# Reordering the hand-over from routing to the expert passes: the pass-table semaphores, where the pick is transposed, and the three-part bf16 split of the rows shared between ScalarE and VectorE

A Trainium2 kernel in raw Bass, reviewed for correctness before it was run.

## The reference

~~~python
import jax, jax.numpy as jnp
from jax import lax
import numpy as np
D_MODEL = 1024
BATCH = 1
SEQ = 256
DEPTH = 1
DEC_BATCH = 1
DEC_SEQ = 32
PAST_LEN = 256
CHUNK = 64
Q_BLOCK = 128
ATT_WIDTH = D_MODEL // 2
HEAD_DIM = 64
N_HEADS = ATT_WIDTH // HEAD_DIM
IDX_HEADS = 8
IDX_DIM = 64
TOPK_MAX = 256
POOL_WIDTH = D_MODEL - ATT_WIDTH
POOL_WINDOWS = (2, 4, 8, 16)
POOL_GROUPS = 4
POOL_GROUP_WIDTH = POOL_WIDTH // POOL_GROUPS
POOL_PAST = 15
N_EXPERTS = 32
TOP_K = 4
D_FF = D_MODEL
SWIGLU_LIMIT = 7.0
SWIGLU_ALPHA = 1.702
LN_EPS = 1e-5
DEEPNORM_ALPHA = (2 * DEPTH) ** 0.25
DEEPNORM_BETA = (8 * DEPTH) ** -0.25
Q_OFF = 0
K_OFF = Q_OFF + N_HEADS * HEAD_DIM
V_OFF = K_OFF + HEAD_DIM
QI_OFF = V_OFF + HEAD_DIM
KI_OFF = QI_OFF + IDX_HEADS * IDX_DIM
WI_OFF = KI_OFF + IDX_DIM
U_OFF = WI_OFF + IDX_HEADS
IN_COLS = U_OFF + POOL_WIDTH
kernel_name = "hymba_dsa_pool_moe_deepnorm_stream"
def _layer_norm(x, g, b):
    xf = x.astype(jnp.float32)
    mu = jnp.mean(xf, axis=-1, keepdims=True)
    xc = xf - mu
    var = jnp.mean(xc * xc, axis=-1, keepdims=True)
    y = xc * lax.rsqrt(var + LN_EPS)
    return (y * g.astype(jnp.float32) + b.astype(jnp.float32)).astype(x.dtype)
def _split_proj(h, w_in):
    B, T, _ = h.shape
    p = h @ w_in
    q = p[..., Q_OFF:K_OFF].reshape(B, T, N_HEADS, HEAD_DIM)
    k = p[..., K_OFF:V_OFF]
    v = p[..., V_OFF:QI_OFF]
    qi = p[..., QI_OFF:KI_OFF].reshape(B, T, IDX_HEADS, IDX_DIM)
    ki = p[..., KI_OFF:WI_OFF]
    wi = p[..., WI_OFF:U_OFF]
    u = p[..., U_OFF:IN_COLS]
    return q, k, v, qi, ki, wi, u
def _dsa_attend(q, wi, qi, q_pos, k_all, v_all, ki_all, k_pos, topk):
    idx_logits = jnp.einsum('bqhd,bld->bqhl', qi, ki_all).astype(jnp.float32) * (IDX_DIM ** -0.5)
    idx_w = wi.astype(jnp.float32) * (IDX_HEADS ** -0.5)
    score = jnp.einsum('bqh,bqhl->bql', idx_w, jax.nn.relu(idx_logits))
    visible = (k_pos[None, :] // CHUNK) <= (q_pos[:, None] // CHUNK)
    score = jnp.where(visible[None], score, -jnp.inf)
    _, sel = lax.top_k(score, topk)
    gather = jax.vmap(lambda rows, ids: rows[ids])
    k_sel = gather(k_all, sel)
    v_sel = gather(v_all, sel)
    sel_ok = (k_pos[sel] // CHUNK) <= (q_pos[None, :, None] // CHUNK)
    logits = jnp.einsum('bqhd,bqjd->bqhj', q, k_sel).astype(jnp.float32) * (HEAD_DIM ** -0.5)
    logits = jnp.where(sel_ok[:, :, None, :], logits, -jnp.inf)
    probs = jax.nn.softmax(logits, axis=-1).astype(v_sel.dtype)
    out = jnp.einsum('bqhj,bqjd->bqhd', probs, v_sel)
    return out.reshape(out.shape[0], out.shape[1], N_HEADS * HEAD_DIM)
def _dsa_prompt(q, wi, qi, k, v, ki, topk):
    B, S = q.shape[0], q.shape[1]
    nb = S // Q_BLOCK
    pos = jnp.arange(S, dtype=jnp.int32)
    def blocks(a):
        return jnp.moveaxis(a.reshape((B, nb, Q_BLOCK) + a.shape[2:]), 1, 0)
    def one_block(args):
        qb, wb, qib, pb = args
        return _dsa_attend(qb, wb, qib, pb, k, v, ki, pos, topk)
    out = lax.map(one_block, (blocks(q), blocks(wi), blocks(qi), pos.reshape(nb, Q_BLOCK)))
    return jnp.moveaxis(out, 0, 1).reshape(B, S, N_HEADS * HEAD_DIM)
def _pool_mix(u, prefix, pos, pool_w, pool_scale):
    B, T, C = u.shape
    P = prefix.shape[1]
    ext = jnp.concatenate([prefix, u], axis=1).astype(jnp.float32)
    cs = jnp.concatenate([jnp.zeros((B, 1, C), jnp.float32), jnp.cumsum(ext, axis=1)], axis=1)
    means = []
    for g, w in enumerate(POOL_WINDOWS):
        c0, c1 = g * POOL_GROUP_WIDTH, (g + 1) * POOL_GROUP_WIDTH
        wsum = cs[:, P + 1:P + 1 + T, c0:c1] - cs[:, P + 1 - w:P + 1 - w + T, c0:c1]
        count = jnp.minimum(w, pos + 1).astype(jnp.float32)
        means.append(wsum / count[None, :, None])
    diff = (jnp.concatenate(means, axis=-1) - u.astype(jnp.float32)).astype(u.dtype)
    diff = diff.reshape(B, T, POOL_GROUPS, POOL_GROUP_WIDTH)
    y = jnp.einsum('btgc,gcd->btgd', diff, pool_w).reshape(B, T, C)
    return y * pool_scale
def _moe(h, w_router, b_router, w1, b1, w2, b2):
    B, T, D = h.shape
    xt = h.reshape(B * T, D)
    logits = (xt @ w_router + b_router).astype(jnp.float32)
    top_val, top_idx = lax.top_k(logits, TOP_K)
    top_w = jax.nn.softmax(top_val, axis=-1)
    gates = jnp.einsum('nk,nke->ne', top_w, jax.nn.one_hot(top_idx, N_EXPERTS, dtype=jnp.float32)).astype(h.dtype)
    out = jnp.zeros_like(xt)
    for e in range(N_EXPERTS):
        gu = xt @ w1[e] + b1[e]
        gate = jnp.minimum(gu[:, :D_FF], SWIGLU_LIMIT)
        up = jnp.clip(gu[:, D_FF:], -SWIGLU_LIMIT, SWIGLU_LIMIT)
        act = (up + 1) * (gate * jax.nn.sigmoid(SWIGLU_ALPHA * gate))
        out = out + gates[:, e:e + 1] * (act @ w2[e] + b2[e])
    return out.reshape(B, T, D)
def _block_tail(h, att, pool, w_o, ln1_g, ln1_b, w_router, b_router, w1, b1, w2, b2, ln2_g, ln2_b):
    mix = jnp.concatenate([att, pool], axis=-1) @ w_o
    h1 = _layer_norm(DEEPNORM_ALPHA * h + mix, ln1_g, ln1_b)
    m = _moe(h1, w_router, b_router, w1, b1, w2, b2)
    return _layer_norm(DEEPNORM_ALPHA * h1 + m, ln2_g, ln2_b)
def setup_inputs(seed: int = 0) -> dict:
    key = jax.random.key(seed)
    ks = jax.random.split(key, 24)
    f32 = jnp.float32
    nrm = lambda k, shape: jax.random.normal(k, shape, f32)
    w_in = nrm(ks[7], (DEPTH, D_MODEL, IN_COLS)) * D_MODEL ** -0.5
    w_in = w_in.at[:, :, V_OFF:QI_OFF].multiply(DEEPNORM_BETA)
    return {
        'x_prompt': nrm(ks[0], (BATCH, SEQ, D_MODEL)),
        'x_sample': nrm(ks[1], (DEC_BATCH, DEC_SEQ, D_MODEL)),
        'cache_k': nrm(ks[2], (DEPTH, DEC_BATCH, PAST_LEN, HEAD_DIM)),
        'cache_v': nrm(ks[3], (DEPTH, DEC_BATCH, PAST_LEN, HEAD_DIM)),
        'cache_kidx': nrm(ks[4], (DEPTH, DEC_BATCH, PAST_LEN, IDX_DIM)),
        'state_pool': nrm(ks[5], (DEPTH, DEC_BATCH, POOL_PAST, POOL_WIDTH)),
        'ln0_g': 1.0 + 0.02 * nrm(ks[6], (D_MODEL,)),
        'ln0_b': 0.02 * nrm(ks[8], (D_MODEL,)),
        'w_in': w_in,
        'w_o': nrm(ks[9], (DEPTH, D_MODEL, D_MODEL)) * (D_MODEL ** -0.5) * DEEPNORM_BETA,
        'pool_w': nrm(ks[10], (DEPTH, POOL_GROUPS, POOL_GROUP_WIDTH, POOL_GROUP_WIDTH)) * POOL_GROUP_WIDTH ** -0.5,
        'pool_scale': 1.0 + 0.02 * nrm(ks[11], (DEPTH, POOL_WIDTH)),
        'ln1_g': 1.0 + 0.02 * nrm(ks[12], (DEPTH, D_MODEL)),
        'ln1_b': 0.02 * nrm(ks[13], (DEPTH, D_MODEL)),
        'w_router': nrm(ks[14], (DEPTH, D_MODEL, N_EXPERTS)) * D_MODEL ** -0.5,
        'b_router': 0.01 * nrm(ks[15], (DEPTH, N_EXPERTS)),
        'w1': nrm(ks[16], (DEPTH, N_EXPERTS, D_MODEL, 2 * D_FF)) * D_MODEL ** -0.5,
        'b1': 0.01 * nrm(ks[17], (DEPTH, N_EXPERTS, 2 * D_FF)),
        'w2': nrm(ks[18], (DEPTH, N_EXPERTS, D_FF, D_MODEL)) * (D_FF ** -0.5) * DEEPNORM_BETA,
        'b2': 0.01 * nrm(ks[19], (DEPTH, N_EXPERTS, D_MODEL)),
        'ln2_g': 1.0 + 0.02 * nrm(ks[20], (DEPTH, D_MODEL)),
        'ln2_b': 0.02 * nrm(ks[21], (DEPTH, D_MODEL)),
    }
def reference(x_prompt, x_sample, cache_k, cache_v, cache_kidx, state_pool, ln0_g, ln0_b, w_in, w_o,
              pool_w, pool_scale, ln1_g, ln1_b, w_router, b_router, w1, b1, w2, b2, ln2_g, ln2_b):
    hp = _layer_norm(x_prompt, ln0_g, ln0_b)
    hs = _layer_norm(x_sample, ln0_g, ln0_b)
    Bp, S = hp.shape[0], hp.shape[1]
    T = hs.shape[1]
    L_past = cache_k.shape[2]
    topk_p = min(TOPK_MAX, S // 4)
    topk_s = min(TOPK_MAX, (L_past + T) // 4)
    pos_p = jnp.arange(S, dtype=jnp.int32)
    pos_s = L_past + jnp.arange(T, dtype=jnp.int32)
    pos_all = jnp.arange(L_past + T, dtype=jnp.int32)
    kp_l, vp_l, kip_l, pp_l, ks_l, vs_l, kis_l, ps_l = [], [], [], [], [], [], [], []
    for l in range(DEPTH):
        tail = (w_o[l], ln1_g[l], ln1_b[l], w_router[l], b_router[l], w1[l], b1[l], w2[l], b2[l], ln2_g[l], ln2_b[l])
        qp, kp, vp, qip, kip, wip, up = _split_proj(hp, w_in[l])
        att_p = _dsa_prompt(qp, wip, qip, kp, vp, kip, topk_p)
        zero_prefix = jnp.zeros((Bp, POOL_PAST, POOL_WIDTH), up.dtype)
        pool_p = _pool_mix(up, zero_prefix, pos_p, pool_w[l], pool_scale[l])
        kp_l.append(kp)
        vp_l.append(vp)
        kip_l.append(kip)
        pp_l.append(jnp.concatenate([zero_prefix, up], axis=1)[:, -POOL_PAST:])
        hp = _block_tail(hp, att_p, pool_p, *tail)
        qs, kn, vn, qis, kin, wis, us = _split_proj(hs, w_in[l])
        k_all = jnp.concatenate([cache_k[l], kn], axis=1)
        v_all = jnp.concatenate([cache_v[l], vn], axis=1)
        ki_all = jnp.concatenate([cache_kidx[l], kin], axis=1)
        att_s = _dsa_attend(qs, wis, qis, pos_s, k_all, v_all, ki_all, pos_all, topk_s)
        pool_s = _pool_mix(us, state_pool[l], pos_s, pool_w[l], pool_scale[l])
        ks_l.append(kn)
        vs_l.append(vn)
        kis_l.append(kin)
        ps_l.append(jnp.concatenate([state_pool[l], us], axis=1)[:, -POOL_PAST:])
        hs = _block_tail(hs, att_s, pool_s, *tail)
    return (hp, hs, jnp.stack(kp_l), jnp.stack(vp_l), jnp.stack(kip_l), jnp.stack(pp_l),
            jnp.stack(ks_l), jnp.stack(vs_l), jnp.stack(kis_l), jnp.stack(ps_l))
_drawn_inputs = setup_inputs
def setup_inputs(seed=0):
    import zlib
    import numpy as np
    out = dict(_drawn_inputs(seed))
    spreads = {}
    factors = {'pool_scale': 3.45,
     'b_router': 3.426,
     'b1': 8.0,
     'b2': 8.0,
     'ln2_g': 2.946,
     'ln2_b': 2.749}
    for name, (base, spread) in spreads.items():
        noise = np.random.default_rng([zlib.crc32(name.encode()), seed]).standard_normal(out[name].shape)
        drawn = base * np.exp(spread * noise) if base else spread * noise
        out[name] = __import__('jax').numpy.asarray(drawn.astype(out[name].dtype))
    for name, factor in factors.items():
        out[name] = (out[name] * factor).astype(out[name].dtype)
    return out
~~~

## The kernel before

This version passed the check below.

Parts that the change does not touch are left out, as marked.

~~~python
from contextlib import ExitStack
import concourse.bass as bass
from concourse import mybir
F32 = mybir.dt.float32
F32R = mybir.dt.float32r
BF16 = mybir.dt.bfloat16
I32 = mybir.dt.int32
ALU = mybir.AluOpType
ACT = mybir.ActivationFunctionType
AX = mybir.AxisListType.X
P = 128
CHUNK = 64
HEAD_DIM = 64
N_HEADS = 8
POOL_PAST = 15
WINDOWS = (2, 4, 8, 16)
TOP_K = 4
LIMIT = 7.0
SWIGLU_ALPHA = 1.702
LN_EPS = 1e-5
RESIDUAL = 2.0 ** 0.25
HIDDEN_KEY = -1.0e30
TAKEN = -3.0e38
BLK = 64
def encoder_kernel(nc, ins, outs):
# ... lines 26 to 29 left out
    S, D = x_prompt.shape[1:]
    TS = x_sample.shape[1]
    PAST = cache_k.shape[2]
    NE = w_router.shape[2]
    F = w2.shape[2]
    IN = w_in.shape[2]
    KT = D // P
    TOK = S + TS
    NT = 3
    TOKP = NT * P
# ... lines 40 to 42 left out
    K_OFF = N_HEADS * HEAD_DIM
    QI_OFF = K_OFF + 2 * HEAD_DIM
    KI_OFF = QI_OFF + N_HEADS * HEAD_DIM
    U_OFF = KI_OFF + HEAD_DIM + N_HEADS
    KW = HEAD_DIM + N_HEADS
    LAST_BLK = -(-TOK // BLK)
    MAXP = NE + TOK * TOP_K // BLK
    SLOT = 2 * 2 * F
    NSLOT = 6
    FIRST_WIDE = 9
    NARROW_END = 3
    UW = POOL_PAST + S + POOL_PAST + TS
    U_S = POOL_PAST + S
    with ExitStack() as ctx:
        def sb(name, shape, dt=F32):
            return ctx.enter_context(nc.sbuf_tensor(name, shape, dt))
        def sem(name):
            return ctx.enter_context(nc.semaphore(name))
# ... lines 61 to 118 left out
        BP = KT * D + NT * D
# ... lines 120 to 168 left out
        ps = ctx.enter_context(nc.psum_tensor("ps", [P, 8, 512], F32))
# ... lines 170 to 233 left out
        share_done = sem("share_done")
        share_sb = sem("share_sb")
        pv_ps = sem("pv_ps")
        att_ready = sem("att_ready")
        wo_ps = sem("wo_ps")
        h1T_ps = sem("h1T_ps")
        h1T_sb = sem("h1T_sb")
        router_ps = sem("router_ps")
        top_ready = sem("top_ready")
        top_exp = sem("top_exp")
        gates_ready = sem("gates_ready")
        prefix_ps = sem("prefix_ps")
        pass_cols_ready = sem("pass_cols_ready")
        pass_rows = sem("pass_rows")
        passes_ready = sem("passes_ready")
        acc_init = sem("acc_init")
        slot_free = [sem(f"slot_free{s}") for s in range(NSLOT)]
        sel_ready = sem("sel_ready")
        pick_first = sem("pick_first")
        x_first = sem("x_first")
        x_first_sb = sem("x_first_sb")
        pick_ready = sem("pick_ready")
        split_ready = sem("split_ready")
        gate_split = sem("gate_split")
        x_rows = sem("x_rows")
        gx_ready = sem("gx_ready")
        x_gathered = sem("x_gathered")
        xT_ready = sem("xT_ready")
        gate_ready = sem("gate_ready")
        sig_ready = sem("sig_ready")
        up_ready = sem("up_ready")
# ... lines 265 to 269 left out
        y_ready = sem("y_ready")
        giveT_done = sem("giveT_done")
        giveT_ready = sem("giveT_ready")
        comb_done = [sem(f"comb_done{t}") for t in range(NT)]
        acc_done = [sem(f"acc_done{t}") for t in range(NT)]
        last_give = sem("last_give")
        y_act = sem("y_act")
        y_dve = sem("y_dve")
        sum_ps = [sem(f"sum_ps{t}") for t in range(NT)]
        centred = sem("centred")
        half_gate = sem("half_gate")
        half_sig = sem("half_sig")
        half_up = sem("half_up")
        half_prod = sem("half_prod")
        half_h = sem("half_h")
        half_turned = sem("half_turned")
        half_hT = sem("half_hT")
        scaled = sem("scaled")
        def col(e):
            return slice(e, e + 1) if isinstance(e, int) else bass.ds(e, 1)
        def expert_of(engine, p):
            return engine.value_load(passes[0:1, col(p)], min_val=0, max_val=NE - 1)
        def offset_of(engine, p):
            return engine.value_load(passes[0:1, col(p + MAXP)], min_val=0, max_val=(LAST_BLK - 1) * BLK)
        def narrow_from(engine):
            engine.wait_ge(passes_ready, 2)
            return engine.value_load(passes[0:1, 2 * MAXP:2 * MAXP + 1], min_val=NE - NARROW_END,
                                     max_val=MAXP - NARROW_END)
        def last_pass(engine):
            return narrow_from(engine) + (NARROW_END - 1)
        w1_v = w1[0].rearrange("e (h p c) n -> e h p (c n)", h=2, c=4)
        w2_v = w2[0].rearrange("e (p h c) n -> e h p (c n)", h=2, c=4)
        w2_whole = w2[0].rearrange("e (p q) n -> e p (q n)", q=KT)
        w1_t = ring[:, 0:4, :].rearrange("p s (k n) -> p (s k) n", k=2)
        w2_t = ring[:, 4:6, :].rearrange("p s (c n) -> p s c n", c=4)
        x_views = [x_prompt[0].rearrange("(t p) d -> p t d", p=P), x_sample[0]]
        order = [(KI_OFF, KW)] + [(QI_OFF + P * i, P) for i in range(4)] + [(K_OFF, P)] \
            + [(P * i, P) for i in range(4)] + [(U_OFF + P * i, P) for i in range(4)]
        chunk_of = [0] * 5 + [1] * 5 + [2] * 4
        chunks = [(QI_OFF, U_OFF), (0, QI_OFF), (U_OFF, IN)]
        w_in_sb, at = [], 0
# ... lines 311 to 314 left out
        def w1_part(e, s):
            return w1_v[e, s // 2, :, s % 2 * SLOT:(s % 2 + 1) * SLOT]
        def feature(k):
            return slice(k // 4 * 512 + k % 4, (k // 4 + 1) * 512, 4)
        def spot(k):
            return k % 4 * 2 + k // 4
        def quads(w, q):
            return w.rearrange("p (m c) -> p m c", c=4)[:, :, 2 * q:2 * q + 2]
        def proj_bank(i):
            return 4 + (i % 4 if i < 10 else i % 2)
        def share_ps(t):
            return ps[:, 6, 0:4 * tiles[t][1]]
# ... lines 327 to 330 left out
        def _(sp):
            for t in range(2):
                sp.dma_start(rows[:, t, :], x_views[0][:, t, :]).then_inc(x_in[t], 16)
            sp.wait_ge(zero_rows, 1)
            sp.dma_start(rows[0:TS, 2, :], x_views[1]).then_inc(x_in[2], 16)
            sp.dma_start(ln0T[:, 0, :], ln0_g.rearrange("(p j) -> p j", j=KT)).then_inc(ln0T_in, 16)
            sp.dma_start(ln0T[:, 1, :], ln0_b.rearrange("(p j) -> p j", j=KT)).then_inc(ln0T_in, 16)
# ... lines 338 to 357 left out
            sp.dma_start(pool_scale_sb[:, :], pool_scale[0].rearrange("(g p) -> p g", p=P),
                         allow_slow_non_contiguous=True).then_inc(small_in, 16)
            sp.dma_start(w_router_sb[:, :, :], w_router[0].rearrange("(p j) n -> p j n", j=KT)).then_inc(small_in, 16)
            sp.dma_start(b_router_sb[:, :], b_router[0].partition_broadcast(P)).then_inc(small_in, 16)
# ... lines 362 to 393 left out
            def load(p, e, s):
                src = w1_part(col(e), s) if s < 4 else w2_v[col(e), s - 4]
                sp.wait_ge(slot_free[s], p)
                sp.dma_start(ring[:, s, :], src.rearrange("e p n -> p (e n)")).then_inc(w_in_slot[s], 16)
            def load_pair(p, e, s):
                src = w1_v[col(e), s // 2] if s < 4 else w2_whole[col(e)]
                sp.wait_ge(slot_free[s], p)
                sp.wait_ge(slot_free[s + 1], p)
                sp.dma_start(ring[:, s:s + 2, :], src.rearrange("e p n -> p (e n)")).then_inc(w_in_slot[s], 16)
            narrow = narrow_from(sp)
# ... lines 404 to 419 left out
        def _(pool):
            nc.gpsimd.memset(rows[:, 2, :], 0.0).then_inc(zero_rows, 1)
            nc.gpsimd.memset(ident[:, :], 0.0).then_inc(ident0, 1)
            pool.wait_ge(ident0, 1)
# ... lines 424 to 440 left out
            nc.gpsimd.iota(iota_slot[:, :], [[1, LAST_BLK * BLK]], base=0, channel_multiplier=0,
                           allow_small_or_imprecise_dtypes=True).then_inc(const_ready, 1)
            nc.gpsimd.iota(pass_no[:, :], [[0, 1]], base=0, channel_multiplier=1,
                           allow_small_or_imprecise_dtypes=True)
            nc.gpsimd.iota(rcount[:, :, :], [[0, 4], [1, 16]], base=1, channel_multiplier=0,
                           allow_small_or_imprecise_dtypes=True).then_inc(const_ready, 1)
            nc.gpsimd.memset(uext[:, :, 0:POOL_PAST], 0.0).then_inc(const_ready, 1)
            nc.gpsimd.tensor_copy(head_of.rearrange("q (h d) -> q h d", h=N_HEADS),
# ... lines 449 to 473 left out
        def _(pe):
            mm = nc.tensor.matmul
            tr = nc.tensor.transpose
            def rows_to_tokT(ready):
                for t, (t0, n, _) in enumerate(tiles):
# ... lines 479 to 487 left out
                    if t == 2:
                        last.then_inc(ready, 1)
            def keep_warm(n, bank=7):
                for _ in range(n):
                    mm(ps[:, bank, 0:P], ident[:, :], ident[:, :], start=True, stop=True)
# ... lines 493 to 550 left out
            def logits_of(t):
                t0, n, nk = tiles[t]
                k0 = 0 if t < 2 else S
                for h in range(N_HEADS):
# ... lines 555 to 560 left out
                    mm(qk_bank(h)[0:n, 0:nk], qT[r, h // 2, t0:t0 + n], kT2[r, k0:k0 + nk],
                       start=True, stop=True).then_inc(qk_ps, 1)
            pe_groups = [0]
            def attend(t):
# ... lines 565 to 643 left out
            for g in range(4):
                if g >= 2:
                    pe.wait_ge(poolT_sb, g - 1)
                mm(ps[:, 4 + g % 2, 0:TOK], pool_w_sb[:, g, :], diffT[:, g, :],
                   start=True, stop=True).then_inc(poolmm_ps, 1)
            pe.wait_ge(poolT_sb, 4)
            mix(0, pool_ks, False, True)
# ... lines 651 to 682 left out
            rows_to_ps(2, (3,))
            keep_warm(4)
            pe.wait_ge(const_ready, 9)
            pe.wait_ge(gates_ready, 1)
# ... lines 687 to 691 left out
            route(2, 5).then_inc(router_ps, 1)
            keep_warm(3)
            pe.wait_ge(pick_first, 1)
            def gather_first(t, stop):
                for g in range(2):
                    last = mm(ps[g * BLK:(g + 1) * BLK, 2, :], pick0[:, t, 0, :], rows[:, t, g * 512:(g + 1) * 512],
                              start=(t == 0), stop=stop)
                return last
            gather_first(0, False)
            gather_first(1, False)
            pe.wait_ge(gates_ready, 2)
            for u in range(NT):
                mm(ps[:, 5, 0:NE], before[:, :] if u == 2 else ones_b[:, :], chosen_b[:, u, :],
                   start=(u == 0), stop=(u == 2))
            for u in range(NT):
                total = mm(ps[:, 5, NE:2 * NE], ones_b[:, :], chosen_b[:, u, :],
                           start=(u == 0), stop=(u == 2))
            total.then_inc(prefix_ps, 1)
            keep_warm(4)
            pe.wait_ge(pick_ready, 1)
            gather_first(2, True).then_inc(x_first, 1)
            def gather_rows(one, ready, want, done, e):
                pe.wait_ge(ready, want)
                for t in range(NT):
                    for part in range(3):
                        for g in range(2):
                            last = mm(ps[g * BLK:(g + 1) * BLK, 2, :], one[:, t, 0, :],
                                      rows_b[:, t, part, g * 512:(g + 1) * 512],
                                      start=(t == 0 and part == 0), stop=(t == NT - 1 and part == 2))
                last.then_inc(done, 1)
            def turn_x(ready, want, done):
                pe.wait_ge(ready, want)
                for c in range(4):
                    last = tr(ps[:, 2, c * P:(c + 1) * P], gx[:, c:512:4], ident[:, :])
                last.then_inc(done, 1)
            def half_of(w, c, g):
                return w[:, c * F:(c + 1) * F].rearrange("p (m g q) -> p m g q", g=2, q=4)[:, :, g, :]
            def up_products(x, e, free):
                for c in range(2):
                    for g in range(2):
                        mm(ps_gu[g * BLK:(g + 1) * BLK, c, :], sel[:, :], half_of(bias_parts, c, g),
                           start=True, stop=False)
                for k in range(KT):
                    if k % 2 == 0:
                        pe.wait_ge(w_in_slot[k // 2], 16 * (e + 1))
                    w = w1_t[:, k]
                    for c in range(2):
                        for g in range(2):
                            last = mm(ps_gu[g * BLK:(g + 1) * BLK, c, :], x[:, spot(k), :], half_of(w, c, g),
                                      start=False, stop=(k == KT - 1))
                    if free and k % 2 == 1 and k < KT - 1:
                        last.then_inc(slot_free[k // 2], 1)
                return last
            def turn_h():
                for c in range(4):
                    last = tr(ps_hT[:, c * P:(c + 1) * P], h_sb[:, c:512:4], ident[:, :])
                return last
            def down_products(e, h, free):
                if h == 0:
                    for g in range(2):
                        a = 2 * F + g * 512
                        mm(ps_y[g * BLK:(g + 1) * BLK, :], sel[:, :], bias_parts[:, a:a + 512],
                           start=True, stop=False)
                pe.wait_ge(w_in_slot[4 + h], 16 * (e + 1))
                for c in range(4):
                    for g in range(2):
                        last = mm(ps_y[g * BLK:(g + 1) * BLK, :], hT[:, c, h, :],
                                  w2_t[:, h, c, g * 512:(g + 1) * 512],
                                  start=False, stop=(h == 1 and c == 3))
                if free:
                    last.then_inc(slot_free[4 + h], 1)
                return last
            def turn_half(q):
                pe.wait_ge(half_h, q + 1)
# ... lines 766 to 768 left out
            def down_half(q, h):
                pe.wait_ge(half_hT, q + 1)
                for c in (2 * q, 2 * q + 1):
                    for g in range(2):
                        last = mm(ps_y[g * BLK:(g + 1) * BLK, :], hT[:, c, h, :],
                                  w2_t[:, h, c, g * 512:(g + 1) * 512],
                                  start=False, stop=(q == 1 and h == 1 and c == 3))
                return last
            def turn_pick(src, dst, gates_of, done):
                for t in range(NT):
                    mm(dst[:, t * P:(t + 1) * P], src[:, t].rearrange("p h s -> p (h s)"), ident_b[:, :],
                       start=True, stop=True)
                for t in range(NT):
                    last = mm(dst[:, TOKP:TOKP + 3], src[:, t].rearrange("p h s -> p (h s)"),
                              gate_b[:, :, t, gates_of], start=(t == 0), stop=(t == NT - 1))
                last.then_inc(done, 1)
            def combine(t, done, dst=ps_c):
                for g in range(2):
                    last = mm(dst[:, g, :], giveT[:, t * P:(t + 1) * P], y_sb[:, g * 512:(g + 1) * 512],
                              start=True, stop=True)
                last.then_inc(done, 1)
            pe.wait_ge(pass_cols_ready, 1)
            for i in range(2):
                last = mm(ps_pass[:, i, :], pass_cols[:, i:i + 1], ident[:, :], start=True, stop=True)
            last.then_inc(pass_rows, 1)
            keep_warm(4)
            turn_x(x_first_sb, 1, x_gathered)
            keep_warm(4)
            pe.wait_ge(gate_split, 1)
            turn_pick(pick, ps_g, slice(0, 1), giveT_done)
            pe.wait_ge(bias_ready, 1)
            end = last_pass(pe)
            def expert(e, last=False):
                pe.wait_ge(xT_ready, e + 1)
                pe.wait_ge(sel_ready, e + 1)
                up_products(xT, e, True).then_inc(slot_free[3], 1)
                if last:
                    pe.wait_ge(y_ready, e + 1)
                    pe.wait_ge(giveT_ready, e + 1)
                    combine(0, comb_done[0])
                    combine(2, comb_done[2], dst=ps_sum[2])
                    keep_warm(2, bank=4)
                    pe.wait_ge(last_give, 1)
                    turn_half(0)
                    keep_warm(3, bank=4)
                    for g in range(2):
                        a = 2 * F + g * 512
                        mm(ps_y[g * BLK:(g + 1) * BLK, :], sel[:, :], bias_parts[:, a:a + 512],
                           start=True, stop=False)
                    pe.wait_ge(w_in_slot[4], 16 * (e + 1))
                    down_half(0, 0)
# ... lines 820 to 825 left out
                    down_half(1, 0)
                    down_half(1, 1).then_inc(slot_free[5], 1)
                    start_sum(0, e)
                    pe.wait_ge(y_act, 1)
                    pe.wait_ge(y_dve, 1)
                    add_last(0)
                    for t in (1, 2):
                        start_sum(t, e)
                        add_last(t)
                    return
                pe.wait_ge(y_ready, e + 1)
                pe.wait_ge(giveT_ready, e + 1)
                combine(0, comb_done[0])
                pe.wait_ge(split_ready, NT)
                gather_rows(pick, pick_ready, e + 2, x_rows, e)
                pe.wait_ge(h_ready, e + 1)
                turn_h().then_inc(hT_done, 1)
                pe.wait_ge(acc_done[0], e + 1)
                combine(1, comb_done[1])
                pe.wait_ge(hT_ready, e + 1)
                down_products(e, 0, True)
                turn_x(gx_ready, e + 1, x_gathered)
                pe.wait_ge(acc_done[1], e + 1)
                combine(2, comb_done[2])
                down_products(e, 1, True)
                pe.wait_ge(giveT_ready, e + 2)
                turn_pick(pick, ps_g, col(expert_of(pe, e + 1)), giveT_done)
            with pe.Fori(0, end) as e:
                expert(e)
            def start_sum(t, e):
                n = tiles[t][1]
                for u in ((0,), (2, 1), ())[t]:
                    pe.wait_ge(acc_done[u], e + 1)
                for g in range(2):
                    mm(ps_sum[t][0:n, g, :], ident[0:n, 0:n], out_acc[0:n, t, g * 512:(g + 1) * 512],
                       start=True, stop=False)
            def add_last(t):
                n = tiles[t][1]
                for g in range(2):
                    r = slice(g * BLK, (g + 1) * BLK)
                    last = mm(ps_sum[t][0:n, g, :], last_giveT[r, t * P:t * P + n], last_y[r, :], start=False, stop=True)
                last.then_inc(sum_ps[t], 1)
            expert(end, last=True)
        @block.scalar
        def _(act):
            copy = nc.scalar.copy
            def sqrt_of(base, ts=range(NT)):
                for t in ts:
# ... lines 874 to 897 left out
            def take(i):
# ... lines 899 to 901 left out
                if i in (0, 5):
                    lo, raw = (kiT2, kwT) if i == 0 else (kT2, kvT)
                    for half in range(2):
                        r = slice(half * HEAD_DIM, (half + 1) * HEAD_DIM)
                        copy(lo[r, 0:S], bank[0:HEAD_DIM, 0:S])
                        copy(lo[r, S + PAST:S + PAST + TS], bank[0:HEAD_DIM, S:TOK])
                    copy(raw[0:w, :], bank[0:w, 0:TOK]).then_inc(proj_sb, 1)
                elif i < 5:
                    copy(qiT[:, i - 1, :], bank[:, 0:TOK]).then_inc(proj_sb, 1)
                elif i < 10:
                    copy(qT[:, i - 6, :], bank[:, 0:TOK]).then_inc(proj_sb, 1)
                else:
                    g = i - 10
                    copy(uext[:, g, POOL_PAST:U_S], bank[:, 0:S])
                    copy(uext[:, g, U_S + POOL_PAST:UW], bank[:, S:TOK]).then_inc(proj_sb, 1)
            for i in range(6):
                take(i)
# ... lines 919 to 924 left out
            act.wait_ge(kvrow_ps, 1)
            copy(kv_rows[:, 0:2, :], ps[:, 1, 0:2 * (P + KW)].rearrange("p (t n) -> p t n", t=2)).then_inc(kvrow_sb, 1)
            act.wait_ge(kvrow_ps, 2)
            copy(kv_rows[0:TS, 2, :], ps[0:TS, 2, 0:P + KW]).then_inc(kvrow_sb, 1)
            def relu_of(t):
                _, n, nk = tiles[t]
# ... lines 931 to 966 left out
            def invT_copy(t):
                n = tiles[t][1]
                act.wait_ge(invT_ps, t + 1)
                copy(invT[:, 0:n], ps[0:N_HEADS, 7, 0:n]).then_inc(invT_sb, 1)
                act.wait_ge(share_done, t + 1)
                copy(probs[:, 0:4 * n], share_ps(t)[:, 0:4 * n]).then_inc(share_sb, 1)
            exp_of(0)
            take(10)
# ... lines 975 to 980 left out
            act.wait_ge(stateT_ps, 1)
            copy(uext[:, :, U_S:U_S + POOL_PAST],
                 ps[:, 4, 0:4 * POOL_PAST].rearrange("p (g n) -> p g n", g=4)).then_inc(stateT_sb, 1)
            probsT_copies(1)
            invT_copy(1)
            exp_of(2)
            act.wait_ge(lastu_ps, 1)
            copy(last_u[:, :, :], ps[0:POOL_PAST, 4:6, :]).then_inc(lastu_sb, 1)
            probsT_copies(2)
            invT_copy(2)
# ... lines 991 to 995 left out
            sqrt_of(NT, (2,))
            tokT_copies(h1T_ps, h1T_sb, h1T_banks, (4,))
            act.wait_ge(top_ready, 2)
            nc.scalar.activation(expo[:, :, :], shifted[:, :, :], ACT.Exp).then_inc(top_exp, 1)
            def gated_high(done):
                for g in range(2):
                    r = slice(g * BLK, (g + 1) * BLK)
                    nc.scalar.activation(y_sb[0:BLK, g * 512:(g + 1) * 512], ps_y[r, :], ACT.Copy,
                                         scale=gcol[r, :]).then_inc(done, 1)
            act.wait_ge(x_first, 1)
            copy(gx, ps[:, 2, :]).then_inc(x_first_sb, 1)
            act.wait_ge(x_gathered, 1)
            copy(xT, ps_x).then_inc(xT_ready, 1)
            act.wait_ge(pass_rows, 1)
            copy(passes[:, 0:2 * MAXP].rearrange("p (i n) -> p i n", i=2), ps_pass[:, :, 0:MAXP]).then_inc(passes_ready, 1)
            end = last_pass(act)
            def expert(e, last=False):
                if last:
                    act.wait_ge(giveT_done, e + 1)
                    act.wait_ge(y_ready, e + 1)
                    copy(last_giveT, ps_g[:, 0:TOKP])
                    nc.scalar.activation(gate_cols[:, :], ps_g[:, TOKP:TOKP + 3], ACT.Copy,
                                         accum_out=gcol[:, :]).then_inc(last_give, 1)
                    for q in range(2):
                        act.wait_ge(half_gate, q + 1)
                        nc.scalar.activation(quads(sig_sb, q), quads(g_sb, q), ACT.Sigmoid,
                                             scale=SWIGLU_ALPHA).then_inc(half_sig, 1)
                        act.wait_ge(half_turned, q + 1)
                        copy(hT[:, 2 * q:2 * q + 2],
                             ps[:, 7, 2 * q * P:2 * (q + 1) * P].rearrange("p (c h s) -> p c h s", c=2, h=2))\
                            .then_inc(half_hT, 1)
                    nc.scalar.activation(std[:, 0:1], eps[:, :], ACT.Sqrt)
                    act.wait_ge(last_give, 1)
                    act.wait_ge(slot_free[5], e + 1)
                    nc.scalar.activation(last_y[0:BLK, :], ps_y[0:BLK, :], ACT.Copy, scale=gcol[0:BLK, :]).then_inc(y_act, 1)
                    return
                act.wait_ge(gate_ready, e + 1)
                nc.scalar.activation(sig_sb, g_sb, ACT.Sigmoid, scale=SWIGLU_ALPHA).then_inc(sig_ready, 1)
                act.wait_ge(x_rows, e + 1)
                copy(gx, ps[:, 2, :]).then_inc(gx_ready, 1)
                act.wait_ge(hT_done, e + 1)
                copy(hT, ps_hT.rearrange("p (c h s) -> p c h s", c=4, h=2)).then_inc(hT_ready, 1)
                act.wait_ge(x_gathered, e + 2)
                copy(xT, ps_x).then_inc(xT_ready, 1)
                act.wait_ge(giveT_done, e + 1)
                act.wait_ge(comb_done[2], e + 1)
                copy(giveT[:, :], ps_g[:, 0:TOKP])
                nc.scalar.activation(gate_cols[:, :], ps_g[:, TOKP:TOKP + 3], ACT.Copy,
                                     accum_out=gcol[:, :]).then_inc(giveT_ready, 1)
                act.wait_ge(giveT_ready, e + 2)
                act.wait_ge(slot_free[5], e + 1)
                gated_high(y_high)
            with act.Fori(0, end) as e:
# ... lines 1049 to 1066 left out
        def _(dve):
# ... lines 1068 to 1123 left out
            for t, (_, n, _) in enumerate(tiles):
                link(v.tensor_tensor(rows[0:n, t, :], rows[0:n, t, :], lnb[0:n, 0, :], ALU.mult))
                v.tensor_tensor(rows[0:n, t, :], rows[0:n, t, :], lnb[0:n, 1, :], ALU.add).then_inc(ln_done, 1)
            dve.wait_ge(ln_done, NT)
            dve.wait_ge(kvrow_sb, 2)
# ... lines 1129 to 1237 left out
            def choose(ts, n):
# ... lines 1239 to 1246 left out
                v.tensor_tensor(shifted[:, tl, :], logits[:, tl, :],
                                top8[:, tl, 0:1].broadcast_to([P, len(ts), NE]), ALU.subtract).then_inc(top_ready, 1)
                link(v.memset(top8[:, tl, TOP_K:8], -TAKEN))
                for t in ts:
# ... lines 1251 to 1260 left out
            def one_hot(dst, at, slots, n_tiles=NT):
                return v.tensor_tensor(dst,
                                       slots.unsqueeze(1).unsqueeze(1).broadcast_to([P, n_tiles, 2, BLK]),
                                       at.unsqueeze(3).broadcast_to([P, n_tiles, 2, BLK]), ALU.is_equal)
# ... lines 1265 to 1268 left out
            dve.wait_ge(prefix_ps, 1)
            put(slice(0, 2), 2, ps[:, 4, 0:2 * NE])
            one_hot(pick0[:, 0:2], place[:, 0:2, 0:1], first_slots, 2).then_inc(pick_first, 1)
            choose((2,), TS)
            dve.wait_ge(gates_ready, 2)
            dve.wait_ge(prefix_ps, 2)
            put(slice(2, 3), 1, ps[:, 5, 0:NE])
            one_hot(pick0[:, 2:3], place[:, 2:3, 0:1], first_slots, 1).then_inc(pick_ready, 1)
            select(slice(0, 1))
            count = ps[:, 5, NE:2 * NE]
            link(v.tensor_scalar(n_pass, count, float(BLK), 1.0, ALU.is_gt, ALU.add))
            for b in range(2, LAST_BLK):
                link(v.scalar_tensor_tensor(n_pass, count, float(b * BLK), n_pass, ALU.is_gt, ALU.add))
            link(v.tensor_tensor_scan(incl, n_pass, n_pass, 0.0, ALU.add, ALU.bypass))
            v.tensor_scalar(passes[:, 2 * MAXP:2 * MAXP + 1], incl[0:1, NE - 1:NE], -float(NARROW_END), None, ALU.add)\
                .then_inc(passes_ready, 1)
            link(v.tensor_scalar(past, incl, pass_no[:, :], None, ALU.is_le))
            v.tensor_reduce(pass_cols[:, 0:1], past, AX, ALU.add)
            link(v.tensor_tensor(n_pass, n_pass, past, ALU.mult))
            link(v.tensor_reduce(pass_cols[:, 1:2], n_pass, AX, ALU.add))
            v.tensor_scalar(pass_cols[:, 1:2], pass_cols[:, 1:2], pass_no[:, :], -float(BLK), ALU.subtract, ALU.mult)\
                .then_inc(pass_cols_ready, 1)
            dve.wait_ge(top_exp, 1)
            link(v.tensor_tensor(weighed[:, :, :], expo[:, :, :], chosen[:, :, :], ALU.mult))
            link(v.tensor_reduce(top_s[:, :], weighed[:, :, :], AX, ALU.add))
            link(v.tensor_scalar(top_s[:, :], top_s[:, :], 1.0, None, ALU.max))
            link(v.reciprocal(top_r[:, :], top_s[:, :]))
            v.tensor_tensor(gate_w[:, :, 0:NE], weighed[:, :, :],
                            top_r[:, :].unsqueeze(2).broadcast_to([P, NT, NE]), ALU.mult).then_inc(gates_ready, 1)
            dve.wait_ge(gates_ready, 3)
            link(v.tensor_copy(pick, pick0))
            link(v.tensor_copy(gate_b[:, 0], gate_w[:, :, :]))
            link(v.tensor_tensor(gate_w[:, :, :], gate_w[:, :, :], gate_b[:, 0], ALU.subtract))
            link(v.tensor_copy(gate_b[:, 1], gate_w[:, :, :]))
            v.tensor_tensor(gate_b[:, 2], gate_w[:, :, :], gate_b[:, 1], ALU.subtract).then_inc(gate_split, 1)
            for t, (_, n, _) in enumerate(tiles):
                v.tensor_scalar(out_acc[0:n, t, :], rows[0:n, t, :], RESIDUAL, None, ALU.mult).then_inc(acc_init, 1)
            dve.wait_ge(acc_init, NT)
            v.tensor_scalar(giveT[:, :], rows[:, 0, 0:TOKP], 0.0, None, ALU.mult).then_inc(giveT_ready, 1)
            v.tensor_scalar(y_sb[:, :], rows[:, 0, :], 0.0, None, ALU.mult).then_inc(y_ready, 1)
            dve.wait_ge(x_gathered, 1)
            for t in range(NT):
                link(v.tensor_copy(rows_b[:, t, 0, :], rows[:, t, :]))
                link(v.tensor_tensor(rows[:, t, :], rows[:, t, :], rows_b[:, t, 0, :], ALU.subtract))
                link(v.tensor_copy(rows_b[:, t, 1, :], rows[:, t, :]))
                v.tensor_tensor(rows_b[:, t, 2, :], rows[:, t, :], rows_b[:, t, 1, :], ALU.subtract).then_inc(split_ready, 1)
            def gated_low(e):
                for g in range(2):
                    r = slice(g * BLK, (g + 1) * BLK)
                    dve.wait_ge(y_high, 2 * e + 1 + g)
                    ins = v.scalar_tensor_tensor(y_sb[BLK:P, g * 512:(g + 1) * 512], ps_y[r, :], gcol[r, :],
                                                 y_sb[0:BLK, g * 512:(g + 1) * 512].bitcast(F32),
                                                 ALU.mult, ALU.subtract)
                ins.then_inc(y_ready, 1)
            def swiglu(gu, gate, sig, up, prod, want, h_out):
                dve.wait_ge(gu, want)
                v.tensor_scalar(g_sb, ps_gu[:, 0, :], LIMIT, None, ALU.min).then_inc(gate, 1)
                v.tensor_scalar(u_sb, ps_gu[:, 1, :], LIMIT, -LIMIT, ALU.min, ALU.max).then_inc(up, 1)
                dve.wait_ge(gate, want)
                dve.wait_ge(up, want)
# ... lines 1329 to 1332 left out
            def swiglu_half(q, e):
                g_q, u_q = quads(g_sb, q), quads(u_sb, q)
                dve.wait_ge(slot_free[3], e + 1)
                v.tensor_scalar(g_q, quads(ps_gu[:, 0, :], q), LIMIT, None, ALU.min).then_inc(half_gate, 1)
                v.tensor_scalar(u_q, quads(ps_gu[:, 1, :], q), LIMIT, -LIMIT, ALU.min, ALU.max).then_inc(half_up, 1)
# ... lines 1338 to 1349 left out
            def expert(e, last=False):
                if not last:
                    dve.wait_ge(giveT_done, e + 1)
                    following = expert_of(dve, e + 1)
                    slots = iota_slot[:, bass.ds(offset_of(dve, e + 1), BLK)]
                    one_hot(pick, place[:, :, col(following)], slots).then_inc(pick_ready, 1)
                if last:
                    for q in range(2):
                        swiglu_half(q, e)
                    for t in range(NT):
                        accumulate(t, comb_done[t], e + 1, acc_done[t], src=ps_sum[t])
                    dve.wait_ge(slot_free[5], e + 1)
                    dve.wait_ge(last_give, 1)
                    v.tensor_scalar(last_y[BLK:P, :], ps_y[BLK:P, :], gcol[BLK:P, :], None, ALU.mult).then_inc(y_dve, 1)
# ... lines 1364 to 1366 left out
                accumulate(1, comb_done[1], e + 1, acc_done[1])
                dve.wait_ge(slot_free[4], e + 1)
                select(col(following))
                accumulate(2, comb_done[2], e + 1, acc_done[2])
# ... lines 1371 to 1385 left out
            def centre(t):
                n = tiles[t][1]
                v.scalar_tensor_tensor(halves(out_acc[0:n, t, :]), ps_sum[t][0:n], moments[0:n, t, 0:1],
                                       halves(lnb[0:n, 0, :]), ALU.subtract, ALU.mult).then_inc(centred, 1)
                dve.wait_ge(std_ready, 2 * NT + t + 1)
                v.reciprocal(rstd[0:n, t:t + 1], std[0:n, t:t + 1]).then_inc(norm_ready, 1)
# ... lines 1392 to 1403 left out
_INS = ['x_prompt', 'x_sample', 'cache_k', 'cache_v', 'cache_kidx', 'state_pool', 'ln0_g', 'ln0_b', 'w_in', 'w_o',
        'pool_w', 'pool_scale', 'ln1_g', 'ln1_b', 'w_router', 'b_router', 'w1', 'b1', 'w2', 'b2', 'ln2_g', 'ln2_b']
_OUTS = [(1, 256, 1024), (1, 32, 1024), (1, 1, 256, 64), (1, 1, 256, 64), (1, 1, 256, 64), (1, 1, 15, 512),
         (1, 1, 32, 64), (1, 1, 32, 64), (1, 1, 32, 64), (1, 1, 15, 512)]
def kernel(**inputs):
# ... lines 1409 to 1414 left out
    for name in _INS:
        a = _np.ascontiguousarray(inputs[name])
        arrays[f"in_{name}_dram"] = a
        ins.append(nc.dram_tensor(f"in_{name}_dram", a.shape, _mybir.dt.from_np(a.dtype), kind="ExternalInput").ap())
    for i, shape in enumerate(_OUTS):
        outs.append(nc.dram_tensor(f"out_{i}_dram", shape, _mybir.dt.float32, kind="ExternalOutput").ap())
# ... lines 1421 to 1424 left out
~~~

## The change

The change shortens the stretch between routing and the first expert pass. The pass count gets its own semaphore, so engines can read it before the pass table lands. The transposed pick for pass `e` moves into the up projection of the same pass. The first two bf16 parts of the rows are now rounded on ScalarE, while VectorE only subtracts, so the split runs across two engines.

~~~diff
--- before.py
+++ after.py
@@ -245,8 +245,12 @@
         prefix_ps = sem("prefix_ps")
         pass_cols_ready = sem("pass_cols_ready")
         pass_rows = sem("pass_rows")
         passes_ready = sem("passes_ready")
+        count_ready = sem("count_ready")
+        part_high = sem("part_high")
+        part_rest = sem("part_rest")
+        part_mid = sem("part_mid")
         acc_init = sem("acc_init")
         slot_free = [sem(f"slot_free{s}") for s in range(NSLOT)]
         sel_ready = sem("sel_ready")
         pick_first = sem("pick_first")
@@ -287,13 +291,14 @@
         scaled = sem("scaled")
         def col(e):
             return slice(e, e + 1) if isinstance(e, int) else bass.ds(e, 1)
         def expert_of(engine, p):
+            engine.wait_ge(passes_ready, 1)
             return engine.value_load(passes[0:1, col(p)], min_val=0, max_val=NE - 1)
         def offset_of(engine, p):
             return engine.value_load(passes[0:1, col(p + MAXP)], min_val=0, max_val=(LAST_BLK - 1) * BLK)
         def narrow_from(engine):
-            engine.wait_ge(passes_ready, 2)
+            engine.wait_ge(count_ready, 1)
             return engine.value_load(passes[0:1, 2 * MAXP:2 * MAXP + 1], min_val=NE - NARROW_END,
                                      max_val=MAXP - NARROW_END)
         def last_pass(engine):
             return narrow_from(engine) + (NARROW_END - 1)
@@ -709,8 +714,9 @@
             total.then_inc(prefix_ps, 1)
             keep_warm(4)
             pe.wait_ge(pick_ready, 1)
             gather_first(2, True).then_inc(x_first, 1)
+            keep_warm(2)
             def gather_rows(one, ready, want, done, e):
                 pe.wait_ge(ready, want)
                 for t in range(NT):
                     for part in range(3):
@@ -725,9 +731,9 @@
                     last = tr(ps[:, 2, c * P:(c + 1) * P], gx[:, c:512:4], ident[:, :])
                 last.then_inc(done, 1)
             def half_of(w, c, g):
                 return w[:, c * F:(c + 1) * F].rearrange("p (m g q) -> p m g q", g=2, q=4)[:, :, g, :]
-            def up_products(x, e, free):
+            def up_products(x, e):
                 for c in range(2):
                     for g in range(2):
                         mm(ps_gu[g * BLK:(g + 1) * BLK, c, :], sel[:, :], half_of(bias_parts, c, g),
                            start=True, stop=False)
@@ -738,11 +744,15 @@
                     for c in range(2):
                         for g in range(2):
                             last = mm(ps_gu[g * BLK:(g + 1) * BLK, c, :], x[:, spot(k), :], half_of(w, c, g),
                                       start=False, stop=(k == KT - 1))
-                    if free and k % 2 == 1 and k < KT - 1:
+                    if k % 2 == 1 and k < KT - 1:
                         last.then_inc(slot_free[k // 2], 1)
-                return last
+                    if k == 1:
+                        pe.wait_ge(gate_split, 1)
+                        pe.wait_ge(giveT_ready, e + 1)
+                        turn_pick(pick, ps_g, col(expert_of(pe, e)), giveT_done)
+                last.then_inc(slot_free[3], 1)
             def turn_h():
                 for c in range(4):
                     last = tr(ps_hT[:, c * P:(c + 1) * P], h_sb[:, c:512:4], ident[:, :])
                 return last
@@ -786,23 +796,20 @@
                 for g in range(2):
                     last = mm(dst[:, g, :], giveT[:, t * P:(t + 1) * P], y_sb[:, g * 512:(g + 1) * 512],
                               start=True, stop=True)
                 last.then_inc(done, 1)
+            end = last_pass(pe)
+            turn_x(x_first_sb, 1, x_gathered)
             pe.wait_ge(pass_cols_ready, 1)
             for i in range(2):
                 last = mm(ps_pass[:, i, :], pass_cols[:, i:i + 1], ident[:, :], start=True, stop=True)
             last.then_inc(pass_rows, 1)
-            keep_warm(4)
-            turn_x(x_first_sb, 1, x_gathered)
-            keep_warm(4)
-            pe.wait_ge(gate_split, 1)
-            turn_pick(pick, ps_g, slice(0, 1), giveT_done)
+            keep_warm(2)
             pe.wait_ge(bias_ready, 1)
-            end = last_pass(pe)
             def expert(e, last=False):
                 pe.wait_ge(xT_ready, e + 1)
                 pe.wait_ge(sel_ready, e + 1)
-                up_products(xT, e, True).then_inc(slot_free[3], 1)
+                up_products(xT, e)
                 if last:
                     pe.wait_ge(y_ready, e + 1)
                     pe.wait_ge(giveT_ready, e + 1)
                     combine(0, comb_done[0])
@@ -847,10 +854,8 @@
                 turn_x(gx_ready, e + 1, x_gathered)
                 pe.wait_ge(acc_done[1], e + 1)
                 combine(2, comb_done[2])
                 down_products(e, 1, True)
-                pe.wait_ge(giveT_ready, e + 2)
-                turn_pick(pick, ps_g, col(expert_of(pe, e + 1)), giveT_done)
             with pe.Fori(0, end) as e:
                 expert(e)
             def start_sum(t, e):
                 n = tiles[t][1]
@@ -1007,8 +1012,13 @@
             act.wait_ge(x_gathered, 1)
             copy(xT, ps_x).then_inc(xT_ready, 1)
             act.wait_ge(pass_rows, 1)
             copy(passes[:, 0:2 * MAXP].rearrange("p (i n) -> p i n", i=2), ps_pass[:, :, 0:MAXP]).then_inc(passes_ready, 1)
+            for t in range(NT):
+                copy(rows_b[:, t, 0, :], rows[:, t, :]).then_inc(part_high, 1)
+            for t in range(NT):
+                act.wait_ge(part_rest, t + 1)
+                copy(rows_b[:, t, 1, :], rows[:, t, :]).then_inc(part_mid, 1)
             end = last_pass(act)
             def expert(e, last=False):
                 if last:
                     act.wait_ge(giveT_done, e + 1)
@@ -1280,9 +1290,9 @@
             for b in range(2, LAST_BLK):
                 link(v.scalar_tensor_tensor(n_pass, count, float(b * BLK), n_pass, ALU.is_gt, ALU.add))
             link(v.tensor_tensor_scan(incl, n_pass, n_pass, 0.0, ALU.add, ALU.bypass))
             v.tensor_scalar(passes[:, 2 * MAXP:2 * MAXP + 1], incl[0:1, NE - 1:NE], -float(NARROW_END), None, ALU.add)\
-                .then_inc(passes_ready, 1)
+                .then_inc(count_ready, 1)
             link(v.tensor_scalar(past, incl, pass_no[:, :], None, ALU.is_le))
             v.tensor_reduce(pass_cols[:, 0:1], past, AX, ALU.add)
             link(v.tensor_tensor(n_pass, n_pass, past, ALU.mult))
             link(v.tensor_reduce(pass_cols[:, 1:2], n_pass, AX, ALU.add))
@@ -1307,11 +1317,12 @@
             v.tensor_scalar(giveT[:, :], rows[:, 0, 0:TOKP], 0.0, None, ALU.mult).then_inc(giveT_ready, 1)
             v.tensor_scalar(y_sb[:, :], rows[:, 0, :], 0.0, None, ALU.mult).then_inc(y_ready, 1)
             dve.wait_ge(x_gathered, 1)
             for t in range(NT):
-                link(v.tensor_copy(rows_b[:, t, 0, :], rows[:, t, :]))
-                link(v.tensor_tensor(rows[:, t, :], rows[:, t, :], rows_b[:, t, 0, :], ALU.subtract))
-                link(v.tensor_copy(rows_b[:, t, 1, :], rows[:, t, :]))
+                dve.wait_ge(part_high, t + 1)
+                v.tensor_tensor(rows[:, t, :], rows[:, t, :], rows_b[:, t, 0, :], ALU.subtract).then_inc(part_rest, 1)
+            for t in range(NT):
+                dve.wait_ge(part_mid, t + 1)
                 v.tensor_tensor(rows_b[:, t, 2, :], rows[:, t, :], rows_b[:, t, 1, :], ALU.subtract).then_inc(split_ready, 1)
             def gated_low(e):
                 for g in range(2):
                     r = slice(g * BLK, (g + 1) * BLK)
~~~

## The check

The check is the build for the chip, then a run in the instruction-level simulator with its race detector on. The run must end, and the outputs must be finite and agree with the reference within bounds. The ways it can end:

A. it passes
B. a data race: two accesses to the same memory (SBUF, PSUM or DRAM) that nothing orders, a PSUM bank conflict among them
C. a semaphore race: a wait that different increments can meet, or an increment or clear that is not ordered with a wait and can change what the wait sees
D. deadlock or hang: instructions wait on each other for ever, whether the build finds the cycle, the simulator stops, or the run times out
E. NaN or inf turns up in an output or on the way
F. wrong values: finite, but they differ from the reference by more than the check allows
G. a read of memory that was never written or still holds another tile's data, or an access out of bounds
H. the build refuses the kernel: no space, an operand or instruction that the hardware rules do not allow, or a check of the builder such as low-precision accumulation
I. the chip stops the program with an error

## The review, before the run

**Pass table.** VectorE writes column `2 * MAXP` and raises `count_ready` once; `narrow_from` waits for 1. ScalarE writes columns `0:2 * MAXP` and raises `passes_ready` once; `expert_of` now waits for 1. The two byte ranges are disjoint, so an early count read does not touch the copy. The visible `offset_of` call on VectorE follows `expert_of` on that engine, so it is covered. Neither semaphore has two producers any more.

**turn_pick inside up_products.** `ps_g` was last read by ScalarE in pass e-1. `giveT_ready` is 1 from VectorE plus one per pass, so `giveT_ready >= e + 1` means that read is over. At e = 0 the wait takes VectorE's increment, and ScalarE cannot supply it first because it needs `giveT_done` from this same code.

- `pick`: VectorE rewrites it after `giveT_done >= e + 1`. The next `turn_pick` follows `gather_rows`, which waited for `pick_ready >= e + 2`. The first use is gated by `gate_split`. Safe.
- Expert index: `passes[0]` counts `incl <= 0`, which is 0, matching the old `slice(0, 1)`. In the last pass `end` is total-1, still inside the table.
- PSUM: `turn_half` writes bank 7 only after `last_give`, which points to `ps_g` in bank 7. The open `ps_gu` groups then lie in other banks, so the `start=True` flags do not clear their bits. `keep_warm` on bank 7 precedes it on the same engine.
- `slot_free`: k = 1, 3, 5 raise slots 0 to 2, and the final `last` raises slot 3 once. `turn_pick` has its own local `last`. Counts are unchanged.

**Deadlock.** PE's early `last_pass` needs `count_ready`, which needs only `prefix_ps` 2, already issued. `turn_x` needs `x_first_sb`. Inside the first up projection PE needs `gate_split`, `giveT_ready` 1 and `passes_ready` 1; none of them depends on a later PE step. ScalarE waits for `part_rest`; VectorE produces it after `x_gathered` and `part_high`, both already available. VectorE enters its loop after the split and waits for `giveT_done` 1, which PE reaches without it. No cycle.

**Row split.** `part_high`, `part_rest` and `part_mid` each count to 3 from one producer. VectorE overwrites `rows[:, t]` only after ScalarE has read it (`part_high, t + 1`). ScalarE reads the remainder after `part_rest`, and the last subtraction follows `part_mid`. PE's `split_ready` 3 covers all three parts through that chain. ScalarE's first read of `rows` is behind `pass_rows`, hence behind `pass_cols_ready` and the layer norm. `gather_first` reads are behind `x_gathered`. The three parts still sum to the row whatever the rounding of the first two, so numerics hold.

**Doubtful: VectorE write after its own read.** `v.tensor_scalar(y_sb[:, :], rows[:, 0, :], ...)` reads tile 0, and the next VectorE work writes `rows[:, 0, :]`. The removed `link(v.tensor_copy(...))` used to stand between them; now only waits on other engines do. The engine is an in-order queue, as the Trainium skill (Tensor engine page) states, so the earlier read leads the later write. Every visible `link` guards a read after write, except the one on `pick`, so this probably passes.

**Least trusted: `ps_pass` against the first up projection.** PE formerly held `up_products` until ScalarE had copied `ps_pass` (`passes_ready` 2). Now `xT_ready` comes before that copy, so PE can write the bias products and k = 0, 1 into `ps_gu` while `ps_pass` is being read. The wait in `expert_of` comes only at k == 1. The other banks come out as x 2, `ps_y` 4 and `ps_g` 7, leaving `ps_gu` most likely 0 and 1. Old code rules out banks 2 and 7 for `ps_pass`, since writes there followed it with no wait for ScalarE's copy. If it lies in bank 0 or 1, this is a race; in banks 3 to 6 it is safe, because those are written only after `passes_ready`. The definition is not shown; a bank outside `ps_gu` is likelier.

Chances: A 0.62, B 0.27, C 0.02, D 0.03, E 0.01, F 0.02, G 0.01, H 0.02, I 0.00

Forecast: A

## The result

The version failed with a data race.

~~~text
RaceCondition: Single-core race (core 0)
WRITE(rows) without proper synchronization with prior op READ(rows) which is DVE instruction #285, but this WRITE is only synchronized with DVE instructions through #284.
Prior Instruction I-2052 : DVE TensorScalarPtr wait:S[acc_init]>=3 out=[dt.float32r@giveT_set:[[384, 128], [1, 384]]] in=[dt.float32@rows_set:[[3072, 128], [1, 384]], 0] op0=AluOpType.mult reverse0=False op1=AluOpType.bypass reverse1=False apply_transpose=False is_tensor_scalar_addr=False is_scalar_tensor_tensor=False is_tensor_tensor_scan=False negate_second_output=False  update:S[giveT_ready]++1
Current Instruction I-2056 : DVE TensorTensor wait:S[part_high]>=1 out=[dt.float32@rows_set:[[3072, 128], [1, 1024]]] in=[dt.float32@rows_set:[[3072, 128], [1, 1024]], dt.bfloat16@area_set+6528:[[27776, 128], [1, 1024]]] op=AluOpType.subtract  update:S[part_rest]++1
~~~

## The repair

A later version passed the same check. Against the failing version:

~~~diff
--- before.py
+++ after.py
@@ -1308,20 +1308,20 @@
             dve.wait_ge(gates_ready, 3)
             link(v.tensor_copy(pick, pick0))
             link(v.tensor_copy(gate_b[:, 0], gate_w[:, :, :]))
             link(v.tensor_tensor(gate_w[:, :, :], gate_w[:, :, :], gate_b[:, 0], ALU.subtract))
             link(v.tensor_copy(gate_b[:, 1], gate_w[:, :, :]))
             v.tensor_tensor(gate_b[:, 2], gate_w[:, :, :], gate_b[:, 1], ALU.subtract).then_inc(gate_split, 1)
             for t, (_, n, _) in enumerate(tiles):
                 v.tensor_scalar(out_acc[0:n, t, :], rows[0:n, t, :], RESIDUAL, None, ALU.mult).then_inc(acc_init, 1)
             dve.wait_ge(acc_init, NT)
-            v.tensor_scalar(giveT[:, :], rows[:, 0, 0:TOKP], 0.0, None, ALU.mult).then_inc(giveT_ready, 1)
-            v.tensor_scalar(y_sb[:, :], rows[:, 0, :], 0.0, None, ALU.mult).then_inc(y_ready, 1)
+            v.tensor_scalar(giveT[:, :], out_acc[:, 0, 0:TOKP], 0.0, None, ALU.mult).then_inc(giveT_ready, 1)
+            v.tensor_scalar(y_sb[:, :], out_acc[:, 0, :], 0.0, None, ALU.mult).then_inc(y_ready, 1)
             dve.wait_ge(x_gathered, 1)
             for t in range(NT):
                 dve.wait_ge(part_high, t + 1)
                 v.tensor_tensor(rows[:, t, :], rows[:, t, :], rows_b[:, t, 0, :], ALU.subtract).then_inc(part_rest, 1)
             for t in range(NT):
                 dve.wait_ge(part_mid, t + 1)
                 v.tensor_tensor(rows_b[:, t, 2, :], rows[:, t, :], rows_b[:, t, 1, :], ALU.subtract).then_inc(split_ready, 1)
             def gated_low(e):
                 for g in range(2):
~~~

## Why

**Cause.** Three lines on VectorE matter, in code order:

- `v.tensor_scalar(giveT[:, :], rows[:, 0, 0:TOKP], 0.0, None, ALU.mult).then_inc(giveT_ready, 1)` reads tile 0 of `rows`. This is I-2052, DVE instruction #285 in the message.
- `v.tensor_scalar(y_sb[:, :], rows[:, 0, :], 0.0, None, ALU.mult).then_inc(y_ready, 1)` reads the same tile.
- `v.tensor_tensor(rows[:, t, :], rows[:, t, :], rows_b[:, t, 0, :], ALU.subtract).then_inc(part_rest, 1)` writes it. I-2056 waits for `part_high` 1. The line before it waits for `t + 1`, so this is the trip t = 0.

**What the write waits for.** VectorE's last wait on its own work is `dve.wait_ge(acc_init, NT)`. Three instructions raise `acc_init`, and the printed #285 carries the wait for 3. The third is therefore #284, exactly where the message says the synchronisation stops.

The two later waits do not extend it:

- `x_gathered` comes from PE's `turn_x(x_first_sb, 1, x_gathered)`, which does not wait for `giveT_ready` or `y_ready`.
- `part_high` comes from ScalarE copies that follow `act.wait_ge(pass_rows, 1)`. That traces back to `pass_cols_ready`, which VectorE raised before the `acc_init` instructions.

Nothing tells VectorE that #285 has finished reading, so its write to `rows` is unordered with that read.

**Why the earlier version passed.** There the loop began with `link(v.tensor_copy(rows_b[:, t, 0, :], rows[:, t, :]))` on VectorE, and the subtraction followed that link. The body of `link` is left out. Its use before dependent instructions, and the earlier pass, fit a wait for the linked instruction to complete. Such a wait would also cover the VectorE instructions before it, the two readers among them. Moving the copy to ScalarE kept the order between the copy and the subtraction, through `part_high`, but lost this second service.

**Tiles 1 and 2.** Their earlier VectorE reads in this stretch are the `out_acc` instructions, which the `acc_init` wait covers. Only tile 0 is exposed.

**Repair.** Both changed lines matter: they read `out_acc[:, 0, ...]` instead of `rows[:, 0, ...]`. Afterwards neither zeroing instruction touches `rows`. The last VectorE reads of `rows` before the subtraction are the `acc_init` instructions, already waited for.

The new source is safe at both ends:

- Its writers raise `acc_init`, which is waited for.
- The next writes to `out_acc` are the accumulations, handed `comb_done`. PE raises `comb_done[0]` only after waiting for `y_ready` and `giveT_ready` at `e + 1`, so both reads are over.

The result is still zero, because the factor is 0.0. This removes the conflicting access and so cures the race. Every line of the repair belongs to it.

**Not settled.** The tool printed one conflict, so no run shows whether the `y_sb` read would be reported next. It comes after #285 and no wait covers it either. Waiting for `giveT_ready` 1 and `y_ready` 1 before the loop should also serve; not run. The new semaphores, the moved `turn_pick` and the `ps_pass` order are unchanged in the version that passed.

## On a chip

Harm on a chip is unlikely: both reads multiply by 0.0, so any finite value in `rows`, old or new, gives zero, and the `y_sb` instruction lies between #285 and the write. This rests on the code. Between consecutive VectorE instructions, the Trainium skill's VectorE page measures stale data for a read after a write; nothing shown measures one instruction's write overtaking an earlier instruction's read.

## The review in hindsight

The review found the right place and saw that "now only waits on other engines do" stand between the read and the write. It then judged that this probably passes, with "so the earlier read leads the later write", taking in-order issue for completed order. The Trainium skill's VectorE page warns that program order on that engine does not replace a semaphore for a read after a write, which is also the case it measured.

The support offered, "Every visible `link` guards a read after write", proves nothing. The removed `link(v.tensor_copy(rows_b[:, t, 0, :], rows[:, t, :]))` guarded both kinds: the copy reads `rows` and the next instruction overwrites it. The link on `gate_b[:, 0]` is of the same double kind. Neither shows that a write after a read may go unguarded.

Tracing the last VectorE increment known at the write, `acc_init` 3, and then the origins of `x_gathered` and `part_high`, would have shown that the two `rows[:, 0, ...]` reads are not covered.

The order the review trusted least was that of `ps_pass` instead. That order is unchanged in the version that passed.

## What to carry to other kernels

When an instruction moves to another engine, list everything its old completion wait ordered, including earlier reads on the old engine that the wait covered only by coming later. For each overwrite, find the last completion on the same engine that a wait really reaches, and trace waits on other engines back to their origin. In-order issue on one engine did not satisfy the race detector for a write after a read. Where a read serves only to produce zeros, taking it from another buffer can remove the hazard without a new wait; check that the buffer holds finite values, that its writers are waited for, and that its next overwrite is ordered after the read.
